# A change to a kernel

A Trainium2 kernel in raw Bass. Each change is traced through the code before it is run; then its result is given, and at the end why.

## The inputs

From the reference program:

~~~python
D_MODEL = 1024
BATCH = 1
SEQ = 256
DEPTH = 1
GRID_W = 64
CTX_LEN = 256
HEAD_DIM = 64
ROPE_THETA = 10000.0
NORM_EPS = 1e-6
Q_BLOCK = 128
DIFF_HEADS = 4
DIFF_V_DIM = 2 * HEAD_DIM
DIFF_WIDTH = DIFF_HEADS * DIFF_V_DIM
GQA_Q_HEADS = 8
GQA_KV_HEADS = 2
GQA_GROUP = GQA_Q_HEADS // GQA_KV_HEADS
GQA_WIDTH = GQA_Q_HEADS * HEAD_DIM
MIX_WIDTH = DIFF_WIDTH + GQA_WIDTH
GQA_KV_WIDTH = GQA_KV_HEADS * HEAD_DIM
IN_COLS = 3 * DIFF_WIDTH + GQA_WIDTH + 2 * GQA_KV_WIDTH
_IN_SPLITS = (DIFF_WIDTH, 2 * DIFF_WIDTH, 3 * DIFF_WIDTH,
              3 * DIFF_WIDTH + GQA_WIDTH, 3 * DIFF_WIDTH + GQA_WIDTH + GQA_KV_WIDTH)
PEER_HEADS = 8
PEER_N_KEYS = 128
PEER_N_EXPERTS = PEER_N_KEYS * PEER_N_KEYS
PEER_QUERY_DIM = 256
PEER_HALF = PEER_QUERY_DIM // 2
PEER_TOPK = 16
PEER_CHUNK = 128
CONV_WIDTH = 512
CONV_K = 31
HGRN_HEADS = 4
HGRN_DK = 128
HGRN_DV = 128
HGRN_KW = HGRN_HEADS * HGRN_DK
HGRN_VW = HGRN_HEADS * HGRN_DV
CHUNK = 64
MEM_LEN = 256
XA_HEADS = 4
TOP_K = 2
def setup_inputs(seed=0):
    out = dict(first_inputs(seed))
    for name, value in second_inputs(seed + 1).items():
        if name != "x":
            out[name + "_2"] = value
    return out
def setup_inputs(seed=0):
    import zlib
    import numpy as np
    out = dict(_drawn_inputs(seed))
    spreads = {}
    factors = {'norm1_g': 5.014,
     'norm2_g': 5.535,
     'diff_lq1': 8.0,
     'diff_subln_g': 2.946,
     'gqa_q_norm_g': 8.0,
     'gqa_k_norm_g': 8.0,
     'norm_mix_g_2': 3.256,
     'conv_ln_g_2': 25.837,
     'conv_ln_b_2': 28.834,
     'hgrn_onorm_g_2': 7.222,
     'norm_xa_g_2': 8.0,
     'norm_mem_g_2': 4.026,
     'router_group_b_2': 64.0,
     'router_expert_b_2': 29.304,
     'final_norm_g_2': 7.861,
     'diff_lq2': 2.9,
     'conv_b_2': 8.0,
     'norm_ffn_g_2': 8.0,
     'router_group_w_2': 2.99,
     'router_expert_w_2': 2.887,
     'moe_w_gate_2': 2.777}
    for name, (base, spread) in spreads.items():
        noise = np.random.default_rng([zlib.crc32(name.encode()), seed]).standard_normal(out[name].shape)
        drawn = base * np.exp(spread * noise) if base else spread * noise
        out[name] = jnp.asarray(drawn.astype(out[name].dtype))
    for name, factor in factors.items():
        out[name] = (out[name] * factor).astype(out[name].dtype)
    return out
~~~

## The kernel

This version passes the check below. Parts that the changes do not touch are left out, as marked.

~~~python
import math
from contextlib import ExitStack
import numpy as np
import concourse.bass as bass
from concourse import mybir
F32 = mybir.dt.float32
F32R = mybir.dt.float32r
U32 = mybir.dt.uint32
I32 = mybir.dt.int32
ALU = mybir.AluOpType
ACT = mybir.ActivationFunctionType
AX = mybir.AxisListType.X
P = 128
# ... lines 14 to 35 left out
HALF_PAIRS = PTOP // 2
# ... lines 37 to 47 left out
ATTEND_AT = {s * HALF_PAIRS + q: 12 + i for i, (s, q) in enumerate(((0, 0), (0, 2), (0, 4), (0, 6), (1, 0), (1, 2), (1, 4)))}
# ... lines 49 to 79 left out
for _n, _w in (("ident", 128), ("iota", 128), ("ones", 128), ("before", 128), ("halves", 128), ("swap", 128),
# ... lines 81 to 119 left out
def build(nc, t):
    ctx = ExitStack()
    with ctx:
# ... lines 123 to 128 left out
        def S(name):
            name = FAMILY.get(name, name)
            if name not in sems:
                sems[name] = ctx.enter_context(nc.semaphore(name))
            return sems[name]
# ... lines 134 to 148 left out
        bank = [ctx.enter_context(nc.psum_tensor(f"bank{i}", [P, 512], F32)) for i in range(8)]
# ... lines 150 to 157 left out
        ident, ones, halves, swap = cst("ident"), cst("ones"), cst("halves"), cst("swap")
# ... lines 159 to 181 left out
        Pb = area(4480, 3072).rearrange("p (i r k) -> p i r k", i=3, r=2)
# ... lines 183 to 278 left out
        w_exp = [area(20480, 12288), area(8192, 12288)]
        slot_at = [[w[:, 2048 * s:2048 * (s + 1)] for w in w_exp] for s in range(6)]
        slot_at += [[ring[:, 4096 * a + 2048 * s:4096 * a + 2048 * (s + 1)] for a in range(2)] for s in range(2)]
        slot_at += [[H[:], work[:, 2048:4096]], [X[:], work[:, 0:2048]]]
        h_tok, x_tok = three(area(0, 2048), TT), three(area(2048, 2048), TT)
        x_turned = [bank[b][:] for b in range(4, 8)]
        junk5 = three(area(4096, 2048), 4)
        logitT = area(6144, 256)
        ffn_g = work[:, 0:1024]
        hg = three(area(4096, 1024), KT)
        hg_spent = area(4096, 1024)
        y_hi, y_lo = (big_parts[:, a:a + 1024] for a in (6144, 5120))
        sel, selw = three(area(7168, 256), TT), three(area(7424, 256), TT)
        selT = big_parts[:, 7680:7936]
        w_slot = small[:, 136:137]
        silu, hid = small[:, 140:652], small[:, 652:1164]
        hidT = three(small[:, 1164:1676], 4)
        fin_g = const[:, 256:1280]
        x5 = three(work[:, 2048:4096], TT)
        chosen, weight, place = (three(small[:, 1700 + 64 * i:1764 + 64 * i], TT) for i in range(3))
        r_w = three(small[:, 1892:2180], KT)
        r_b = small[:, 2180:2216]
        scr = area(7936, 256)
        logit = three(scr[:, 0:72], TT)
        g8, gm8, i8, em8 = (three(scr[:, 72 + 16 * i:88 + 16 * i], TT) for i in range(4))
        gi8, ei8 = (three(scr[:, 136 + 16 * i:152 + 16 * i].bitcast(U32), TT) for i in range(2))
        grp, gex = three(scr[:, 168:176], TT), three(scr[:, 176:184], TT)
        prod = scr[:, 184:248].rearrange("p (t g e) -> p t g e", t=TT, g=GROUPS)
        rr = small[:, 2216:2300]
        gif, eif, eid = three(rr[:, 0:2], TT), three(rr[:, 2:6], TT), three(rr[:, 6:10], TT)
        gsm, e21, den, w12 = rr[:, 10:12], rr[:, 12:14], rr[:, 14:16], three(rr[:, 16:20], TT)
        most, rnd = rr[:, 20:21], rr[:, 21:22]
        rounds = rr[:, 22:23].bitcast(I32)
        ss5, ri5 = rr[:, 24:26], rr[:, 26:28]
        first5, second5, bias5 = rr[:, 36:38], rr[:, 38:40], rr[:, 40:42]
        spare5 = rr[:, 42:44]
        cmp4 = rr[:, 28:32]
        fin_part = rr[:, 32:36]
        def unit(n):
            s = (n // 2) % RING
            a = (2 * s + n % 2) * UNIT
            return ring[:, a:a + UNIT].rearrange("p (k n) -> p k n", k=KT)
        def split_unit(m, ring=ring):
            n = FIRST.index(IN_SPLIT[m])
            a = (2 * ((n // 2) % RING) + n % 2) * UNIT
            return ring[:, a:a + (UNIT if m < 4 else 2 * UNIT)]
        def high_of(m):
            return in_hi[m // 2][:, (m % 2) * UNIT:(m % 2 + 1) * UNIT] if m < 4 else in_hi[m - 4]
        def pair_landed(eng, n):
            eng.wait_ge(S(f"ring_full{n % RING}"), 16 * (n // RING + 1))
        def item(i):
            return i // 8, i % 4, i % 8 >= 4
        def score_bank(i, r):
            return 2 * (i % 2) + r if i < 8 else 2 + r
        def PT_bank(i, r):
            tt, _, gqa = item(i)
            return (5, 6)[r] if tt else 4 + r if gqa else 4 + i % 2
# ... lines 336 to 342 stand in the diff
            return slice(P * tiles[0], P * tiles[-1] + P)
        def second_done(eng, what, i):
            eng.wait_ge(S("second_unit_done"), SECOND.index((what, i)) + 1)
        def second_unit(n, ring=ring):
            s = (PAIRS1 + n // 2) % RING
            return ring[:, (2 * s + n % 2) * UNIT:(2 * s + n % 2 + 1) * UNIT]
        def second_bank(what, i):
            return bank[SECOND.index((what, i)) % 4]
        def first_done(eng, what, i):
            eng.wait_ge(S("first_unit_done"), FIRST.index((what, i)) + 1)
        def convolve(eng, steps):
            for s in steps:
                two, j = s // (2 * CONV_K), s // 2 % CONV_K
                i = 2 * two + s % 2
                w = v("conv_w", i * CONV_K + j)
                if j == 0:
                    ins = eng.tensor_scalar(cv[:, i, :], up[:, i, 0:T], w, v("conv_b", i), ALU.mult, ALU.add)
                else:
                    eng.wait_ge(S("taps"), s - 1)
                    ins = eng.scalar_tensor_tensor(cv[:, i, :], up[:, i, j:j + T], w, cv[:, i, :], ALU.mult, ALU.add)
                ins.then_inc(S("taps"), 1)
        block = ctx.enter_context(nc.Block())
        @block.sync
        def _(sp):
            def load_pair(n, src):
                s = n % RING
                sp.dma_start(ring[:, s * 2 * UNIT:(s + 1) * 2 * UNIT], src).then_inc(S(f"ring_full{s}"), 16)
            def load_early(n):
                sp.dma_start(early[n], t["early"][n]).then_inc(S(f"early_in{n // 2}"), 16)
            sp.dma_start(cT, t["cT"]).then_inc(S("c_in"), 16)
            sp.dma_start(X[:], t["xT"]).then_inc(S("x_in"), 16)
            sp.dma_start(area(0, 2048), t["ctxT"]).then_inc(S("ctx_in"), 16)
            for n in range(PAIRS1):
                if n == 1:
                    sp.dma_start(const[:], t["const"]).then_inc(S("const_in"), 16)
                if n == 2:
                    sp.dma_start(vec[:], t["vec"]).then_inc(S("vec_in"), 16)
                if n >= RING:
                    first_done(sp, *FIRST[2 * (n - RING) + 1])
                load_pair(n, t["first"][n])
                if n == FIRST.index(("out", 6)) // 2:
                    load_early(0)
                    sp.wait_ge(S("PT_ready"), 6)
                    load_early(1)
                    sp.wait_ge(S("out0_done"), 8)
                    load_early(2)
                    sp.wait_ge(S("ss2_ready"), base("ss2_ready") + 1)
                    load_early(3)
                    sp.wait_ge(S("scores_ready"), base("scores_ready") + 24)
                    load_early(4)
                    load_early(5)
                    sp.wait_ge(S("pv_ready"), base("pv_ready") + 12)
                    load_early(6)
                    load_early(7)
                if n == FIRST.index(("out", 6)) // 2 + RING:
                    sp.wait_ge(S("ss2b_ready"), base("ss2b_ready") + 1)
                    sp.dma_start(memn.rearrange("p k n -> p (k n)"), t["memT"]).then_inc(S("mem_in"), 16)
# ... lines 400 to 497 left out
        def _(act):
# ... lines 499 to 566 left out
            def exps(i):
                slot = P_slot(i)
                for r in range(2):
                    act.wait_ge(S("nmax_ready"), base("nmax_ready") + 2 * i + r + 1)
                    c = 2 * (i % 3) + r
                    if i >= 3:
                        act.wait_ge(S("PT_ready"), i - 2 if i < 8 else i - 1)
                    act.activation(Pb[:, slot, r, :], bank[score_bank(i, r)][:], ACT.Exp, scale=HD ** -0.5,
                                   bias=nmx[:, c:c + 1], accum_out=rsum[:, c:c + 1]).then_inc(S("exp_ready"), 1)
            def take_PT(i):
                act.wait_ge(S("PT_ready"), i + 1)
                if i >= 2:
                    act.wait_ge(S("pv_ready"), base("pv_ready") + i - 1)
                for r in range(2 if item(i)[2] else 1):
                    ins = act.activation(PTb[:, i % 2, r, :, :].rearrange("p k q -> p (k q)"), bank[PT_bank(i, r)][:], ACT.Copy)
                ins.then_inc(S("PT_taken"), 1)
            def square_od(tt):
                act.wait_ge(S("o_taken"), 8 * tt + 4)
# ... lines 585 to 646 left out
                    ins = act.activation(xv[:, :, i * P:(i + 1) * P], three(bank[5][:, 0:T], TT), ACT.Copy)
                ins.then_inc(S("kv_taken"), 1)
            def weigh(b):
                c = slice(b % 32, b % 32 + 1)
                act.wait_ge(S("dot_ready"), b + 1)
                link(act.activation(acts[:, c], dots[:, c], ACT.Gelu))
                if b % PTOP == 0:
                    act.wait_ge(S("gate_taken"), b // PTOP + 1)
                link(act.activation(weights[:, c], acts[:, c], ACT.Copy, scale=gate_r[:, c]))
                if b >= DIAGS:
                    act.wait_ge(S("block_done"), b - DIAGS + 1)
                act.activation(diag[:, b % DIAGS, :], pair_ident, ACT.Copy, scale=weights[:, c]).then_inc(S("diag_ready"), 1)
            def take_y(tt):
                act.wait_ge(S("block_done"), BLOCKS // 2 * (tt + 1))
                for half in range(2):
                    act.activation(y_rows[:, tt, half * 512:(half + 1) * 512], bank[2 * tt + half][:], ACT.Copy).then_inc(S("y_rows_ready"), 1)
            for i in range(8):
                exps(i)
                if i >= 2:
                    take_PT(i - 2)
            square_od(0)
            take_PT(6)
            exps(8)
            take_PT(7)
            root_od0()
            square_x1(range(0, 3))
            exps(9)
            set_table(ACT.Sqrt)
            square_x1(range(3, 8))
            root_x1(0)
            take_PT(8)
            shift_h2(0)
            for m in range(2):
                take_query(m)
                take_scores(m)
            exps(10)
            take_PT(9)
            take_x_pairs(0, range(4))
            gate_exp(0)
            take_gate(0)
            exps(11)
            for m in range(2, AHEAD):
                take_query(m)
                take_scores(m)
            act.wait_ge(S("pair_ident_ready"), base("pair_ident_ready") + 1)
            kv = 0
            for b in range(BLOCKS):
                s, c = b // PTOP, b % PTOP
                if c % 2 == 0:
                    if b // 2 - 1 in QUERY_AT:
                        take_query(QUERY_AT[b // 2 - 1])
                    if b // 2 - 2 in ATTEND_AT:
                        u = ATTEND_AT[b // 2 - 2]
                        if u < 16:
                            exps(u)
                        if u < 18:
                            take_PT(u - 2)
# ... lines 704 to 710 stand in the diff
                if (s, c) == (0, 13):
                    square_od(1)
                if (s, c) == (1, 4):
                    root_od1()
                if s == 2:
                    if c == 4:
                        square_x1_last()
                    if c == 8:
                        root_x1(1)
                    if c == 11:
                        shift_h2(1)
                if s == 4:
                    if c in (4, 8):
                        take_x_pairs(1, range(0, 2) if c == 4 else range(2, 4))
                    if c == 5:
                        act.wait_ge(S("mem_in"), base("mem_in") + 16)
                        act.activation(sqm, memn, ACT.Square).then_inc(S("sqm_ready"), 1)
                    if c == 11:
                        act.wait_ge(S("ssm_ready"), base("ssm_ready") + 1)
                        act.activation(rsm, bank[5][:, 0:T], ACT.Sqrt, scale=1.0 / D, bias=eps).then_inc(S("stdm_ready"), 1)
                if s in KV_STAGES and c in [2 * q + 2 for q in KV_PAIRS]:
                    take_kv(kv)
                    kv += 1
                if (s, c) == (PH, 4):
                    take_y(0)
                weigh(b)
            take_y(1)
            set_table(ACT.Sqrt)
            for k in range(KT):
                act.wait_ge(S("x2_ready"), base("x2_ready") + k + 1)
                act.activation(sqx[:, k, :], Xv[:, k, :], ACT.Square).then_inc(S("sqx_ready"), 1)
            act.wait_ge(S("ssx_ready"), base("ssx_ready") + 1)
            act.activation(rsx, bank[1][:, 0:T], ACT.Sqrt, scale=1.0 / D, bias=eps2).then_inc(S("stdx_ready"), 1)
            out2 = {"f": lambda i: (ff[:, i, :], ACT.Sigmoid), "q": lambda i: (qq[:, i, :], ACT.Silu),
                    "i": lambda i: (vi[:, :, i * P:(i + 1) * P], ACT.Copy), "ca": lambda i: (caT[:, i, :], ACT.Copy),
                    "cg": lambda i: (sgate[:, i, :], ACT.Sigmoid), "g": lambda i: (gg[:, i, :], ACT.Silu),
                    "gc": lambda i: (gcs[:, i, :], ACT.Sigmoid), "gr": lambda i: (grs[:, i, :], ACT.Sigmoid),
                    }
            def take2(units):
                for what, i in units:
                    second_done(act, what, i)
                    src = second_bank(what, i)[:, 0:T]
                    out, func = out2[what](i)
                    act.activation(out, three(src, TT) if what == "i" else src, func).then_inc(S("taken2"), 1)
            act.wait_ge(S("H3_ready"), base("H3_ready") + KT)
            act.activation(h_hi, Hv, ACT.Copy).then_inc(S("h3_hi_ready"), 1)
            def lead2(m):
                n = SECOND.index(SPLIT[m])
                pair_landed(act, PAIRS1 + n // 2)
                if m >= 2:
                    second_done(act, *SPLIT[m - 2])
                act.activation(w_hi[m % 2], second_unit(n), ACT.Copy).then_inc(S("w2_hi_ready"), 1)
            act.wait_ge(S("lbd_ready"), base("lbd_ready") + 1)
            act.activation(lb, lbd, ACT.Sigmoid).then_inc(S("lb_ready"), 1)
            for i in range(4):
                take2([("ca", i), ("cg", i)])
            take2([("f", i) for i in range(4)])
# ... lines 768 to 924 left out
        def _(pe):
# ... lines 926 to 1006 left out
                        last = nc.tensor.matmul(b[:, 0:T], low[:, k, :], hAll_hi[:, k, T:2 * T], start=False, stop=(k == KT - 1))
                elif what == "dv":
                    m = 4 + i // 2
                    high, low = three(high_of(m), KT), three(split_unit(m, ring_parts), KT)
                    pe.wait_ge(S("in_hi_ready"), m + 1)
                    pe.wait_ge(S("in_lo_ready"), m + 1)
                    for tt in (2 * (i % 2), 2 * (i % 2) + 1):
                        out, c = b[:, (tt % 2) * 2 * P:(tt % 2 + 1) * 2 * P], slice(tt * P, (tt + 1) * P)
                        for k in range(KT):
                            nc.tensor.matmul(out, hAll_hi[:, k, c], high[:, k, :], start=(k == 0), stop=False)
                            nc.tensor.matmul(out, hAll_hi[:, k, c], low[:, k, :], start=False, stop=False)
                            last = nc.tensor.matmul(out, hAll_lo[k // 4][:, k % 4, c], high[:, k, :], start=False, stop=(k == KT - 1))
                else:
                    for tt in range(4):
                        for k in range(KT):
                            last = nc.tensor.matmul(b[:, tt * P:(tt + 1) * P], hAll[:, k, tt * P:(tt + 1) * P], w[:, k, :],
                                                    start=(k == 0), stop=(k == KT - 1))
                last.then_inc(S("first_unit_done"), 1)
                n_win += 1
                if n_win == 7:
                    pe.wait_ge(S("lam_exp"), base("lam_exp") + 1)
                    pe.wait_ge(S("win_taken"), 5)
                    for j in range(2):
                        rope_mm([dkT[:, 2 * j, T:], dkT[:, 2 * j + 1, T:]])
                    pe.wait_ge(S("sqg_ready"), base("sqg_ready") + 1)
                    nc.tensor.matmul(bank[6][:], halves, sq[:, 0, :], start=True, stop=True).then_inc(S("ssg_ready"), 1)
                if n_win == 11:
                    pe.wait_ge(S("win_taken"), 9)
                    for j in range(2):
                        rope_mm([dqT[:, 2 * j, :], dqT[:, 2 * j + 1, :]])
                if n_win in (14, 15):
                    g = n_win - 14
                    pe.wait_ge(S("sqg_ready"), base("sqg_ready") + 3 + 2 * g)
                    pe.wait_ge(S("stdg_ready"), base("stdg_ready") + 1 + g)
                    nc.tensor.matmul(bank[6][:], halves, sq[:, 2 + g, :], start=True, stop=True).then_inc(S("ssg_ready"), 1)
                if n_win == 13:
                    sum_rest(0)
                if n_win == 15:
                    turn_rest(0)
                if n_win == 16:
                    pe.wait_ge(S("gk_normed"), base("gk_normed") + 1)
                    rope_mm([gkT[:, T:]])
            for j in range(2):
                pe.wait_ge(S("gq_normed"), base("gq_normed") + j + 1)
                rope_mm([gqT[:, 2 * j, :], gqT[:, 2 * j + 1, :]])
            sum_rest(1)
            def scores(i):
                tt, t_, gqa = item(i)
                q = gqT if gqa else dqT
                if i == 0:
                    pe.wait_ge(S("rope_done"), 4)
                    pe.wait_ge(S("win_taken"), 18)
                if i == 4:
                    pe.wait_ge(S("rope_done"), 7)
                for r in range(2):
                    k = gkT if gqa else dkT[:, t_, :]
                    if i >= 2:
                        pe.wait_ge(S("exp_ready"), base("exp_ready") + 2 * (i - (2 if i < 8 else 1)) + (r + 1 if i < 8 else 2))
                    a = HD * r
                    nc.tensor.matmul(bank[score_bank(i, r)][:], q[a:a + HD, t_, tt * P:(tt + 1) * P], k[a:a + HD, :],
                                     start=True, stop=True).then_inc(S("scores_ready"), 1)
            def transposes(i):
                tt, _, gqa = item(i)
# ... lines 1070 to 1077 stand in the diff
                last.then_inc(S("PT_ready"), 1)
            def pv(i):
# ... lines 1080 to 1086 stand in the diff
                        if gqa:
                            last = nc.tensor.matmul(o[HD * r:HD * (r + 1), :], gvs[:, k, HD * r:HD * (r + 1)], PTb[:, i % 2, r, k, :],
                                                    start=(k == 0), stop=(k == 3))
                        else:
                            last = nc.tensor.matmul(o, dvs[:, k, t_ * P:(t_ + 1) * P], PTb[:, i % 2, 0, k, :], start=(k == 0), stop=(k == 3))
                last.then_inc(S("pv_ready"), 1)
            def sum_od0():
                pe.wait_ge(S("sqo_ready"), base("sqo_ready") + 1)
                pe.wait_ge(S("exp_ready"), base("exp_ready") + 14)
                nc.tensor.matmul(bank[0][:], ones, sqo, start=True, stop=True).then_inc(S("sso_ready"), 1)
            def sum_od1():
                pe.wait_ge(S("exp_ready"), base("exp_ready") + 32)
                pe.wait_ge(S("sqo1_ready"), base("sqo1_ready") + 1)
                nc.tensor.matmul(bank[2][:], ones, sqo, start=True, stop=True).then_inc(S("sso1_ready"), 1)
            OUT0 = FIRST.index(("out", 0))
            def sum_x1(k):
                pe.wait_ge(S("sq2_ready"), base("sq2_ready") + k + 1)
                last = nc.tensor.matmul(bank[7][:, 0:P], ones, sq2[0][:, k, :], start=(k == 0), stop=(k == KT - 1))
                if k == KT - 1:
                    last.then_inc(S("ss2_ready"), 1)
            def sum_x1_last():
                pe.wait_ge(S("sq2b_ready"), base("sq2b_ready") + 1)
                for k in range(KT):
                    last = nc.tensor.matmul(bank[6][:, 0:P], ones, sq2[1][:, k, :], start=(k == 0), stop=(k == KT - 1))
                last.then_inc(S("ss2b_ready"), 1)
            def out_first():
                pe.wait_ge(S("o_taken"), 8)
                pe.wait_ge(S("od_normed"), base("od_normed") + 1)
                for n in range(8):
                    if n % 2 == 0:
                        pair_landed(pe, (OUT0 + n) // 2)
                    w = unit(OUT0 + n)
                    if n >= 4:
                        pe.wait_ge(S("x1_ready"), base("x1_ready") + n - 3)
                    for k in range(KT):
                        last = nc.tensor.matmul(out_place(0, n), w[:, k, :], oT[:, 0, k, :], start=(k == 0), stop=(k == KT - 1))
                    last.then_inc(S("out0_done"), 1)
                    if n >= 1:
                        sum_x1(n - 1)
                sum_x1(KT - 1)
            def out_last(n):
                if n == 0:
                    pe.wait_ge(S("o_taken"), 16)
                    pe.wait_ge(S("od1_normed"), base("od1_normed") + 1)
                w = take()
                if n >= 4:
                    pe.wait_ge(S("x1_ready"), base("x1_ready") + n + 5)
                for k in range(KT):
                    last = nc.tensor.matmul(out_place(1, n), w[:, k, :], oT[:, 1, k, :], start=(k == 0), stop=(k == KT - 1))
                last.then_inc(S("first_unit_done"), 1)
            subkeys = three(work[:, 0:2048], 16)
            def query(m):
                n, tiles = QUERIES[m]
                if n < EARLY:
                    w = three(early[n], KT)
                    if m < EARLY:
                        pe.wait_ge(S(f"early_in{n // 2}"), 32)
# ... lines 1144 to 1163 left out
            def turn_x_pairs(tt, bs):
                for b in bs:
# ... lines 1166 to 1168 left out
                    for j in range(4):
                        k, a = 4 * half + j, tt * P + HALF * g
                        for i in range(2):
                            last = nc.tensor.matmul(bank[2 * tt + b % 2][HALF * i:HALF * (i + 1), j * P:(j + 1) * P], Hv[:, k, a:a + HALF], ident,
                                                    start=True, stop=True)
                    last.then_inc(S("x_pairs_turned"), 1)
            def turn_picks(picks, at):
                of_pair = picks.rearrange("p (j i) -> p i j", i=2)
                for g in range(2):
                    a = at + g * PTOP // 2
                    for i in range(2):
                        last = nc.tensor.matmul(bank[7][HALF * i:HALF * (i + 1), a:a + PTOP // 2], ident[:, HALF * g:HALF * (g + 1)],
# ... lines 1181 to 1210 left out
                w = take()
                if u == 0:
                    pe.wait_ge(S("memn_ready"), base("memn_ready") + 1)
                else:
                    pe.wait_ge(S("kv_taken"), u)
                if u < 8:
                    for k in range(KT):
                        last = nc.tensor.matmul(bank[5][:, 0:T], w[:, k, :], memn[:, k, :], start=(k == 0), stop=(k == KT - 1))
                else:
                    for tt in range(TT):
                        for k in range(KT):
                            last = nc.tensor.matmul(bank[5][:, tt * P:(tt + 1) * P], memn[:, k, tt * P:(tt + 1) * P], w[:, k, :],
                                                    start=(k == 0), stop=(k == KT - 1))
                last.then_inc(S("first_unit_done"), 1)
            def turn_y(tt):
                pe.wait_ge(S("y_rows_ready"), 2 * tt + 2)
                for n in range(8):
                    a = (n % 2) * T + tt * P
                    nc.tensor.transpose(bank[4 + n // 2][:, a:a + P], y_rows[:, tt, n * P:(n + 1) * P], ident).then_inc(S("y_turned"), 1)
            for i in range(9):
                scores(i)
                if i >= 2:
                    transposes(i - 2)
                if i == 1:
                    turn_rest(1)
                if i == 4:
                    pe.wait_ge(S("mod_taken"), base("mod_taken") + 1)
                if i >= 3:
                    pv(i - 3)
            transposes(7)
            pv(6)
            sum_od0()
            scores(9)
            pv(7)
            out_first()
            transposes(8)
            scores(10)
            pe.wait_ge(S("PT_taken"), 8)
            for m in range(2):
                query(m)
                key_scores(m)
            transposes(9)
            pv(8)
            scores(11)
            turn_x_pairs(0, range(4))
            turn_rows(0)
            turn_gate(0)
            for m in range(2, AHEAD):
                query(m)
                key_scores(m)
            kvs = 0
            for p in range(BLOCKS // 2):
                s, q = p // HALF_PAIRS, p % HALF_PAIRS
                if s + 1 < STAGES:
                    if q == 3:
                        turn_rows(s + 1)
                    if q == 5:
                        turn_gate(s + 1)
                if (s, q) == (1, 1):
                    sum_od1()
                if p in QUERY_AT:
                    query(QUERY_AT[p])
                if p in ATTEND_AT:
                    u = ATTEND_AT[p]
                    if u < 16:
                        scores(u)
                    pv(u - 3)
                    if u < 18:
                        transposes(u - 2)
                for n in OUT_AT.get(p, ()):
                    out_last(n)
                if (s, q) == (2, 3):
                    sum_x1_last()
                if (s, q) in ((4, 1), (4, 3)):
                    turn_x_pairs(1, range(0, 2) if q == 1 else range(2, 4))
                if (s, q) == (4, 4):
                    sum_mem()
                if s in KV_STAGES and q in KV_PAIRS:
                    kv(kvs)
                    kvs += 1
                add_pair(p)
                if p in QUERY_AT:
                    key_scores(QUERY_AT[p])
                if p == BLOCKS // 2 - 2:
                    pe.wait_ge(S("sc_ready"), len(QUERIES))
                    pe.wait_ge(S("kv_taken"), 16)
                    pe.wait_ge(S("gate_taken"), STAGES)
                    turn_y(0)
            turn_y(1)
            pe.wait_ge(S("fg2_ready"), base("fg2_ready") + 1)
            for k in range(KT):
                pe.wait_ge(S("sqx_ready"), base("sqx_ready") + k + 1)
                last = nc.tensor.matmul(bank[1][:, 0:T], fg2[:, k, :], sqx[:, k, :], start=(k == 0), stop=(k == KT - 1))
            last.then_inc(S("ssx_ready"), 1)
            at2 = [0]
            def take2(what, i):
                n = at2[0]
                assert SECOND[n] == (what, i)
                at2[0] += 1
                if n % 2 == 0:
                    pair_landed(pe, PAIRS1 + n // 2)
                if n >= 4:
                    prior = SECOND[n - 4]
                    if prior in SECOND_ACT:
                        pe.wait_ge(S("taken2"), SECOND_ACT.index(prior) + 1)
                    elif prior[0] in ("co", "ho"):
                        pe.wait_ge(S("merge_taken"), prior[1] + (1 if prior[0] == "co" else 5))
                    elif prior[0] == "xq":
                        pe.wait_ge(S("xq_taken"), base("xq_taken") + prior[1] + 1)
                    elif prior[0] == "mix":
                        pe.wait_ge(S("x3_ready"), base("x3_ready") + prior[1] + 1)
                    else:
                        pe.wait_ge(S("x4_ready"), base("x4_ready") + prior[1] + 1)
                return second_unit(n)
            def project_parts(ms):
                for m in ms:
                    take2(*BETWEEN[m])
                    hi, out = three(w_hi[m % 2], KT), second_bank(*BETWEEN[m])[:, 0:T]
                    lo = three(second_unit(SECOND.index(BETWEEN[m]), ring_parts), KT)
                    pe.wait_ge(S("w2_hi_ready"), m + 1)
# ... lines 1331 to 1474 left out
            def x_turn(h):
# ... lines 1476 to 1478 left out
                for kt in range(TT):
                    for qt in range(TT):
                        last = nc.tensor.transpose(bank[6 + h % 2][:, (2 * kt + qt) * P:(2 * kt + qt + 1) * P],
                                                   xP[:, h, qt, kt * P:(kt + 1) * P], ident)
# ... lines 1483 to 1517 left out
            def turn_tokens(k):
                pe.wait_ge(S("x4_ready"), base("x4_ready") + k + 1)
                for tt in range(TT):
                    last = nc.tensor.transpose(bank[4 + 2 * tt + k // 4][:, (k % 4) * P:(k % 4 + 1) * P], Xv[:, k, tt * P:(tt + 1) * P], ident)
# ... lines 1522 to 1544 left out
            for b in range(4):
                add_zeros(b, first=True)
                if b == 0:
                    pe.wait_ge(S("logitT_ready"), base("logitT_ready") + 1)
                    for tt in range(TT):
                        last = nc.tensor.transpose(bank[6][:, 36 * tt:36 * tt + 36], logitT[0:36, tt * P:(tt + 1) * P], ident[0:36, 0:36])
# ... lines 1551 to 1602 left out
            def turn(q):
                pe.wait_ge(S("hid_ready"), q + 1)
                for k in range(4):
                    last = nc.tensor.transpose(bank[4][:, k * P:(k + 1) * P], hid[:, k * P:(k + 1) * P], ident)
                last.then_inc(S("turn_mm"), 1)
                pe.wait_ge(S("selw_ready"), q + 1)
                for tt in range(TT):
                    last = nc.tensor.transpose(bank[5][:, tt * P:(tt + 1) * P], selw[:, tt, :], ident)
# ... lines 1611 to 1657 left out
        def _(dve):
# ... lines 1659 to 1671 left out
            dve.reduce_sum(group_sum, ident.rearrange("p (j m) -> p m j", j=4)[:, 0:2, :], AX)
            dve.tensor_copy(group_pick, ident.rearrange("p (j m) -> p m j", j=4)[:, 0, :]).then_inc(S("picks_ready"), 1)
# ... lines 1674 to 1782 left out
            def normalise(i):
# ... lines 1784 to 1786 left out
                a, b = Pb[:, P_slot(i), 0, :], Pb[:, P_slot(i), 1, :]
# ... lines 1788 to 1794 left out
            def take_o(i):
                tt, t_, gqa = item(i)
                dve.wait_ge(S("pv_ready"), base("pv_ready") + i + 1)
                dve.tensor_copy(oT[:, tt, t_ + (4 if gqa else 0), :], o_place(i)).then_inc(S("o_taken"), 1)
# ... lines 1799 to 1853 left out
                dve.tensor_copy(rows[:, a:a + PTOP].rearrange("p (j g) -> p g j", g=2),
                                bank[7][:, 0:PTOP].rearrange("p (g j) -> p g j", g=2)).then_inc(S("rows_ready"), 1)
            def normalise_gate(s):
                dve.wait_ge(S("gate_exp"), s + 1)
                c = slice(s % 2, s % 2 + 1)
                link(dve.reciprocal(gsum[:, c], gsum[:, c]))
                dve.tensor_scalar(gate[:, s % 2, :], gate[:, s % 2, :], gsum[:, c], None, ALU.mult).then_inc(S("gate_ready"), 1)
            def dot(b):
                if b % (BLOCKS // 2) == 0:
                    dve.wait_ge(S("x_pairs_ready"), 4 * (b // (BLOCKS // 2)) + 4)
                dve.wait_ge(S(f"gathered{b % GATHERS}"), 16 * (b // GATHERS + 1))
                u = gathered[b % GATHERS][:, 0:UNIT]
                dve.scalar_tensor_tensor(u, u, 1.0, x_pairs[b // (BLOCKS // 2)][:, b % 2, :], ALU.mult, ALU.mult,
                                         accum_out=dots[:, b % 32:b % 32 + 1]).then_inc(S("dot_ready"), 1)
            def mem_norm(ks):
                if ks[0] == 0:
                    dve.wait_ge(S("stdm_ready"), base("stdm_ready") + 1)
                    link(dve.reciprocal(rsm, rsm))
                for k in ks:
                    ins = dve.scalar_tensor_tensor(memn[:, k, :], memn[:, k, :], v("norm_mem_g", k), rsm, ALU.mult, ALU.mult)
                if ks[-1] == KT - 1:
                    ins.then_inc(S("memn_ready"), 1)
            for i in range(8):
                if i == 2:
                    link(take_rest(1))
                    link(dve.tensor_scalar(gs2, mod3[:, 32:40, 0], 1.0, None, ALU.add))
                    dve.tensor_tensor(gs2, gs2, v("norm2_g", 0, 8), ALU.mult).then_inc(S("mod_taken"), 1)
                maxima(i)
                if i >= 1:
                    normalise(i - 1)
                if i >= 4:
                    take_o(i - 4)
            normalise(7)
            take_o(4)
            maxima(8)
            take_o(5)
            normalise_od(0)
            take_o(6)
            take_o(7)
            normalise(8)
            add_out(0, (0, 1))
            maxima(9)
            add_out(0, (2, 3, 4))
            normalise(9)
            add_out(0, (5, 6, 7))
            scale_h2(0)
            maxima(10)
            dve.wait_ge(S("const_in"), 16)
            dve.tensor_tensor(pair_ident, ident[:, 0:HALF], ident[:, HALF:P], ALU.add).then_inc(S("pair_ident_ready"), 1)
            top_keys(0, 0)
            top_keys(0, 1)
            top_pairs(0)
            expert_rows(0)
            take_rows(0)
            normalise_gate(0)
            normalise(10)
            maxima(11)
            take_o(8)
            for b in range(BLOCKS):
                s, c = b // PTOP, b % PTOP
                if s + 1 < STAGES:
                    if c in (1, 3):
                        top_keys(s + 1, c // 2)
                    if c == 4:
                        top_pairs(s + 1)
                    if c == 6:
                        expert_rows(s + 1)
                    if c == 8:
                        take_rows(s + 1)
                    if c == 9:
                        normalise_gate(s + 1)
                if (s, c) == (1, 9):
                    normalise_od(1)
                if (s, c) == (2, 10):
                    scale_h2(1)
                if (s, c) in ((4, 12), (4, 14)):
                    mem_norm(range(0, 4) if c == 12 else range(4, 8))
                dot(b)
                if c % 2 == 1:
                    add_out(1, OUT_AT.get(b // 2, ()))
                if c % 2 == 1 and b // 2 - 1 in ATTEND_AT:
                    u = ATTEND_AT[b // 2 - 1]
                    take_o(u - 3)
                    if u < 16:
                        maxima(u)
                    if u < 17:
                        normalise(u - 1)
            dve.wait_ge(S("dot_ready"), BLOCKS)
            link(dve.tensor_tensor(gain2, v("final_norm_g", 0, 8), v("final_norm_g", 0, 8), ALU.mult))
            link(dve.tensor_scalar(gain2, gain2, EPS, None, ALU.add))
            dve.memset(eps2, EPS * EPS)
            dve.tensor_copy(fg2, each(gain2, P)).then_inc(S("fg2_ready"), 1)
            dve.tensor_tensor(fg_mix, v("final_norm_g", 0, 8), v("norm_mix_g", 0, 8), ALU.mult).then_inc(S("fg_mix_ready"), 1)
            for n in range(8):
                dve.wait_ge(S("y_turned"), 8 + (n | 1) + 1)
                dve.scalar_tensor_tensor(Xv[:, n, :], bank[4 + n // 2][:, (n % 2) * T:(n % 2 + 1) * T], mod3[:, 40 + n, 0:1], Xv[:, n, :],
                                         ALU.mult, ALU.add).then_inc(S("x2_ready"), 1)
            dve.wait_ge(S("stdx_ready"), base("stdx_ready") + 1)
            dve.wait_ge(S("x2_ready"), base("x2_ready") + 8)
            dve.wait_ge(S("fg_mix_ready"), base("fg_mix_ready") + 1)
            link(dve.reciprocal(rsx, rsx))
            for k in range(KT):
                dve.scalar_tensor_tensor(Hv[:, k, :], Xv[:, k, :], fg_mix[:, k:k + 1], rsx, ALU.mult, ALU.mult).then_inc(S("H3_ready"), 1)
            dve.tensor_tensor(lbd, v("lb", 0, 4), v("lb", 4, 4), ALU.subtract).then_inc(S("lbd_ready"), 1)
            dve.wait_ge(S("H3_ready"), base("H3_ready") + KT)
            dve.memset(QE, 0.0)
            dve.memset(KE, 0.0)
            dve.memset(scT, 0.0)
            dve.memset(up[:, :, 0:CONV_K - 1], 0.0)
            dve.wait_ge(S("h3_hi_ready"), base("h3_hi_ready") + 1)
            dve.tensor_tensor(h_lo, Hv, h_hi, ALU.subtract).then_inc(S("h3_lo_ready"), 1)
            dve.wait_ge(S("lb_ready"), base("lb_ready") + 1)
            link(dve.tensor_scalar(lb1, lb, -1.0, 1.0, ALU.mult, ALU.add))
            taps_at = [0]
            def some_taps(n):
                convolve(dve, range(taps_at[0], taps_at[0] + n))
                taps_at[0] += n
            def gate_conv(two):
                a = slice(2 * two, 2 * two + 2)
                dve.wait_ge(S("taken2"), SECOND_ACT.index(("cg", 2 * two + 1)) + 1)
                dve.tensor_tensor(up[:, a, CONV_K - 1:], caT[:, a, :], sgate[:, a, :], ALU.mult).then_inc(S("up_ready"), 1)
                dve.wait_ge(S("up_ready"), two + 1)
            gate_conv(0)
            some_taps(TAPS_EARLY[0])
            gate_conv(1)
            some_taps(TAPS_EARLY[1])
            dve.wait_ge(S("taken2"), SECOND_ACT.index(("f", 3)) + 1)
            for i in range(4):
                ins = dve.tensor_scalar(ff[:, i, :], ff[:, i, :], lb1[:, i:i + 1], lb[:, i:i + 1], ALU.mult, ALU.add)
            ins.then_inc(S("f_ready"), 1)
            dve.wait_ge(S("f_ready"), base("f_ready") + 1)
            dve.tensor_scalar(kk, ff, -1.0, 1.0, ALU.mult, ALU.add).then_inc(S("kk_ready"), 1)
            some_taps(TAPS_EARLY[2])
            dve.wait_ge(S("logf_ready"), base("logf_ready") + 1)
            for i in range(4 * TT):
                ins = dve.tensor_tensor_scan(cum[:, i * P:(i + 1) * P], ones, DE[:, i * P:(i + 1) * P], 0.0, ALU.mult, ALU.add)
            link(ins)
            kkf, qqf = (x.rearrange("p c t -> p (c t)") for x in (kk, qq))
            sc8 = scT.rearrange("p h t n -> p (h t) n")
            def rest2(m):
                n = SECOND.index(SPLIT[m])
                dve.wait_ge(S("w2_hi_ready"), m + 1)
                dve.tensor_tensor(second_unit(n, ring_parts), second_unit(n), w_hi[m % 2], ALU.subtract).then_inc(S("w2_lo_ready"), 1)
            def take_level(n, mask):
# ... lines 1998 to 2036 left out
            take_level(LEVELS, ident)
# ... lines 2038 to 2271 left out
def lay_out(inputs):
# ... lines 2273 to 2335 left out
    c = {"ident": np.eye(P), "ones": np.ones((P, P)), "halves": np.kron(np.eye(2), np.ones((HD, HD)))}
# ... lines 2337 to 2372 left out
~~~

## The check

Each version is built for the chip and then run in the instruction-level simulator with its race detector on. The run must end, and the outputs must be finite and agree with the reference within bounds. A version can fail by a data race, a semaphore race, a deadlock, NaN or inf, wrong values, a read of memory that it has not written, or a refusal by the build. The simulator fills memory that was never written with NaN and refuses most reads of bytes that still belong to an earlier tile.

## Change 1, to the kernel above

~~~diff
--- before.py
+++ after.py
@@ -336,7 +336,7 @@
         def P_slot(i):
             return i % 3 if i < 8 else i % 2
         def o_place(i):
-            return bank[6 if i >= 8 else 6 + i % 2][:, 0:P]
+            return bank[7][:, P * (1 + i % 2):P * (2 + i % 2)] if i >= 8 else bank[6 + i % 2][:, 0:P]
         def out_place(tt, n):
             return bank[((0, 1, 4, 6), (2, 3, 5, 6))[tt][n % 4]][:, 0:P]
         def of(tiles):
@@ -704,7 +704,7 @@
                 elif b // 2 - 1 in QUERY_AT:
                     take_scores(QUERY_AT[b // 2 - 1])
                 if s + 1 < STAGES:
-                    if c == 6:
+                    if c == (6 if s else 8):
                         gate_exp(s + 1)
                     if c == 12:
                         take_gate(s + 1)
@@ -1070,8 +1070,6 @@
                 pe.wait_ge(S("P_ready"), base("P_ready") + i + 1)
                 if i >= 2:
                     pe.wait_ge(S("PT_taken"), i if tt or gqa else i - 1)
-                if tt and gqa:
-                    pe.wait_ge(S("o_taken"), i)
                 for r in range(2 if gqa else 1):
                     for k in range(4):
                         last = nc.tensor.transpose(bank[PT_bank(i, r)][:, k * P:(k + 1) * P], Pb[:, P_slot(i), r, k * P:(k + 1) * P], ident)
@@ -1080,7 +1078,7 @@
                 tt, t_, gqa = item(i)
                 pe.wait_ge(S("PT_taken"), i + 1)
                 if i >= 2:
-                    pe.wait_ge(S("o_taken"), i if tt else i - 1)
+                    pe.wait_ge(S("o_taken"), i - 1)
                 o = o_place(i)
                 for r in range(2 if gqa else 1):
                     for k in range(4):
~~~

### Trace

1. Hunks in order.
 - `o_place`: for i>=8, bank 6 columns 0:128 become bank 7, columns 128:256 (even i) or 256:384 (odd i).
 - `gate_exp(s + 1)`: ACT moves it from c=6 to c=8, in stage 0 only.
 - `transposes`: loses `o_taken >= i` for tt and gqa items (12 to 15).
 - `pv`: the wait for items 8 to 15 drops from `o_taken >= i` to `i - 1`.

2. Do the new columns fit? The last column is 383, below 512. GQA outputs start at partitions 0 and 64, as before. The DVE read through `o_place(i)` follows the same address, so write and read agree.

3. Does `start=True` in `pv` break another sum in bank 7? `sum_x1` accumulates in `bank[7][:, 0:P]`, but its last matmul is issued in `out_first`, before `pv(8)`. Within `pv`, each group runs k=0..3 without interruption. The pick-turning matmuls form their own calls. Cleared bits therefore hurt no open group.

4. Does the removed wait in `transposes` expose bank 6? `PT_bank` gives (5, 6) for tt, and only GQA uses r=1. No o of items 8 and up lies in bank 6 any more. `take_o(6)` precedes the items' maxima and P on DVE. Previous PT contents are covered by `PT_taken >= i` for tt. The hunk closes for bank 6.

5. Does moving `gate_exp(1)` deadlock? DVE's `normalise_gate(1)` waits for it at b=9, before `dot(9)`. ACT at b=8 first needs `exps(13)`, from `maxima(13)` at DVE b=7, and `take_PT(11)`, from transposes at pair 2. `weigh(7)` needs only `dot(7)`. None needs `dot(9)`. With stages of 16 blocks, `gate_exp(1)` is reached. Its body is left out, so whether it uses a bank cannot be checked.

6. Is same-parity overwriting safe? `pv(10)` waits `o_taken >= 9`, so `take_o(8)` has read columns 128:256. `pv(15)` waits 14, so `take_o(13)` is done. The bytes are protected, but adjacent items now share bank 7 at different columns. The Trainium skill's PSUM page says a TensorE write and a VectorE or ScalarE read in one bank and quadrant collide even at disjoint columns, and must be guarded by bank.

7. Is `pv(i)` ordered after `take_o(i-1)` otherwise? For u up to 15, `scores(u)` waits on exps(u-1), which needs `maxima(u-1)`; DVE runs that after `take_o(u-4)`. `pv(u-3)` follows, so `pv(9)` to `pv(12)` close.

8. The tail has no scores. Taking HALF_PAIRS=8 from the c values, u=17 is pair 10: `pv(14)` waits `PT_taken >= 15` and `o_taken >= 13`. `take_PT(14)` needs `normalise(14)`, issued on DVE before `take_o(13)`. DVE reaches `take_o(13)` at b=19, after `dot(19)`; `add_pair(9)` and `weigh(19)` can depend on `dot(19)` but not on the later copy. The printed lines leave the DVE read of bank 7, 256:384, unordered with the PE write of bank 7, 128:256. `pv(15)` against `take_o(14)` is similar.

9. What else lives in bank 7? `turn_picks` writes `bank[7]`, and `take_rows` reads `bank[7][:, 0:PTOP]`. At pair 4, `pv(11)` follows `scores(14)`, which orders it after DVE's `maxima(13)` at b=7. `take_rows(1)` is at DVE b=8, later. Neither printed `pv` wait covers that read; previously `pv(11)` wrote bank 6.

10. The gate path is tighter. ACT at b=12 performs `exps(14)`, `take_PT(12)`, and then `take_gate(1)` in the following branch. PE at pair 6 starts `pv(12)` once `PT_taken >= 13`, precisely when ACT proceeds to `take_gate(1)`. `take_gate`'s body is left out; if it reads the bank-7 picks, the accesses can truly overlap. Steps 8 and 9 do not need it.

11. Could time separate step 8? DVE may finish its short copy before ACT evacuates PT(14), yet that is duration, not a semaphore. No printed wait turns it into order. Left-out query waits could conceivably add an edge, but none is shown for `take_o(13)`.

12. Weighing: addresses and values close, and no cycle appears. The first exposed sharing is around `take_rows(1)` and `pv(11)`, with `take_gate(1)` and the tail `pv(14)` following. The forecast is a PSUM bank conflict reported as a data race; the residual doubt is how strictly disjoint columns are judged and what the left-out waits add.

Verdict before the run: it fails with a data race (chance of passing: 24 in 100).

### Result

The version failed with a data race.

~~~text
PsumBankConflict: PSUM bank conflict (core 0): DVE READ(bank7) and the earlier Activation READ(bank7) both use PSUM bank 7, partitions 0-31, and nothing orders them: the earlier instruction is Activation instruction #121 and engine DVE is only synchronized with Activation instructions through #120.
Prior Instruction I-2231 : ACT Activation wait:S[gate_turned]>=1 out=[dt.float32@misc_set+236:[[6396, 128], [1, 2], [2, 8]]] in=[dt.float32@bank7_set+32:[[512, 128], [1, 16]], 0, 1, 0] func=ActivationFunctionType.Copy  update:S[gate_taken]++1
Current Instruction I-11091 : DVE TensorCopy wait:S[value_products_done]>=9 out=[dt.float32@big_set+8576:[[32768, 128], [1, 128]]] in=[dt.float32@bank7_set+128:[[512, 128], [1, 128]]]  update:S[o_taken]++1
~~~

## Trying a fix

The DVE read waits `value_products_done` >= 9 and starts at bank 7, column 128: `take_o(8)`. The earlier Activation read, instruction #121, waits `gate_turned` >= 1 and covers columns 32 to 47: `take_gate(0)`. DVE knows Activation only through #120. The new `o_place` line puts items 8 to 15 beside the picks, whose DVE and ACT readers are not all ordered against them; the weaker `pv` count leaves more gaps. Every PE write into bank 7 must follow all earlier reads there. Picks need `o_taken` 9; 11 and 12; 15 and 16. `pv` needs `o_taken` >= i; `pv(11)` and `pv(15)` also follow `take_rows` through `dot_ready` 9 and 25; `pv(12)` needs `gate_taken` 2. `take_o(8)` must precede `take_rows(0)`, or the first wait would deadlock. Returning to bank 6 would undo the move.

~~~diff
--- before.py
+++ after.py
@@ -1079,5 +1079,5 @@
                 pe.wait_ge(S("PT_taken"), i + 1)
                 if i >= 2:
-                    pe.wait_ge(S("o_taken"), i - 1)
+                    pe.wait_ge(S("o_taken"), i if tt else i - 1)
                 o = o_place(i)
                 for r in range(2 if gqa else 1):
@@ -1252,4 +1252,5 @@
             scores(11)
             turn_x_pairs(0, range(4))
+            pe.wait_ge(S("o_taken"), 9)
             turn_rows(0)
             turn_gate(0)
@@ -1262,6 +1263,8 @@
                 if s + 1 < STAGES:
                     if q == 3:
+                        pe.wait_ge(S("o_taken"), min(11 + 4 * s, 16))
                         turn_rows(s + 1)
                     if q == 5:
+                        pe.wait_ge(S("o_taken"), min(12 + 4 * s, 16))
                         turn_gate(s + 1)
                 if (s, q) == (1, 1):
@@ -1273,4 +1276,6 @@
                     if u < 16:
                         scores(u)
+                    pe.wait_ge(S("dot_ready"), 2 * p + 1)
+                    pe.wait_ge(S("gate_taken"), 1 if u < 15 else 2)
                     pv(u - 3)
                     if u < 18:
@@ -1903,9 +1908,9 @@
             top_pairs(0)
             expert_rows(0)
+            take_o(8)
             take_rows(0)
             normalise_gate(0)
             normalise(10)
             maxima(11)
-            take_o(8)
             for b in range(BLOCKS):
                 s, c = b // PTOP, b % PTOP
~~~

Each PE write into bank 7 now follows every earlier DVE or ACT read, so readers on different engines are ordered through it. At pair p the waits reach at most `take_o` after `dot(2p + 1)`, which `add_pair(p)` likely needs anyway, so no cycle appears. `take_o(8)` needs only `pv(8)`, issued before `turn_rows(0)`. The risks are the earlier write into `oT`, which may alias something in left-out lines, a hidden user of bank 7, and the moved `gate_exp(1)`. Chance of passing: 80 in 100.

The patched version passed the check.

The run confirms that the patched lines leave no conflict the check finds; the patched version was not run on a chip. The patch cures the fault by real order and keeps the bank-7 placement, the freed `transposes` and the moved `gate_exp`. It gives up the weaker `pv` count, and PE now stops for `o_taken` before turning rows and gates. No run tested its hunks alone. That `take_rows` waits for PE rested on left-out lines, and so did part of the order among the picks' own writes and reads, such as `turn_gate(0)` after `take_rows(0)`.

## Why change 1 failed

The rule is the PSUM page's: two engines may not use one bank and quadrant unordered, reads against reads and disjoint columns included. Before the change, items from 8 on went to bank 6, so none of their copies shared a bank with the picks.

A chip would be harmed if the reads overlap: the page measures ScalarE-read against VectorE-read as a collision with wrong data. That is not run here.

The trace in hindsight. Step 6 decided the forecast with the bank rule, but the pair reported was not named: the trace followed PE writes and began at `take_rows(1)`.

Step 7, "`pv(9)` to `pv(12)` close", is false for `pv(9)`: `scores(12)` needs `maxima(11)`, and DVE issues `take_o(8)` after it. `pv(9)` waits only `o_taken` >= 8, met by items 0 to 7. Step 12, "The first exposed sharing is around `take_rows(1)` and `pv(11)`", is false: `take_o(8)` beside `take_gate(0)` comes before the block loop.

The result settles step 12's doubt about disjoint columns. Step 10 rested on the left-out `take_gate`, and the message shows the ACT copy with the `gate_taken` update reading bank 7. The patched version keeps the `gate_exp` move of step 5 and ends, so that move makes no deadlock there.

To carry over. When a PSUM output moves to another bank, list every access of that bank by every engine, the evacuating reads and the prologue included, and find the wait, or chain of waits, that orders each cross-engine pair that shares a quadrant, even for two reads of disjoint columns.
